# A change to a kernel

A Trainium2 kernel in raw Bass. Each change is traced through the code before it is run; then its result is given, and at the end why.

## The inputs

From the reference program:

~~~python
D_MODEL = 1024
BATCH = 1
SEQ = 128
DEPTH = 2
DEC_BATCH = 1
DEC_SEQ = 512
PAST_LEN = 128
GRID_W = 64
HEAD_DIM = 64
N_GROUPS = 4
GROUP_WIDTH = D_MODEL // N_GROUPS
N_HEADS = GROUP_WIDTH // HEAD_DIM
D_FF = ((8 * D_MODEL // 3 + 255) // 256) * 256
N_MOD = 9
GLA_RANK = 16
GLA_TAU = 16.0
CHUNK = 64
Q_BLOCK = 128
NA_KH = 8
NA_KW = 16
NA_QC = 16
NA_KCB = NA_QC + NA_KW
ROPE_BASE = 10000.0
EPS = 1e-6
SPLIT_SIZES = (GROUP_WIDTH,) * 4 + (2 * GLA_RANK,) + (GROUP_WIDTH,) * 3 + (GROUP_WIDTH,) * 4 + (2 * N_HEADS, 2 * N_HEADS) + (GROUP_WIDTH,) * 4
N_IN = sum(SPLIT_SIZES)
SPLIT_POINTS = tuple(int(s) for s in np.cumsum(SPLIT_SIZES)[:-1])
kernel_name = 'hybrid_diffusion_step'
~~~

The reference program's inputs, by name, type and shape:

~~~text
x_prompt: float32 [1, 128, 1024]
x_sample: float32 [1, 512, 1024]
cache_na_k: float32 [1, 2, 4, 128, 64]
cache_na_v: float32 [1, 2, 4, 128, 64]
state_gla: float32 [1, 2, 2, 4, 64, 64]
state_mlstm_C: float32 [1, 2, 2, 4, 64, 64]
state_mlstm_n: float32 [1, 2, 2, 4, 64]
state_mlstm_m: float32 [1, 2, 2, 4]
state_ret: float32 [1, 2, 2, 4, 64, 64]
c: float32 [1, 1024]
c_ctx: float32 [1024]
w_mod: float32 [2, 1024, 9216]
b_mod: float32 [2, 9216]
norm_w: float32 [2, 6, 1024]
ffn_w1: float32 [2, 2, 1024, 2816]
ffn_w3: float32 [2, 2, 1024, 2816]
ffn_w2: float32 [2, 2, 2816, 1024]
w_in: float32 [2, 1024, 3888]
w_out: float32 [2, 1024, 1024]
gla_w_a2: float32 [2, 2, 16, 256]
gla_b_a: float32 [2, 2, 256]
gla_norm_w: float32 [2, 64]
na_rpb: float32 [2, 4, 15, 31]
mlstm_b_i: float32 [2, 2, 4]
mlstm_b_f: float32 [2, 2, 4]
ret_decay: float32 [2, 2, 4]
ret_norm_w: float32 [2, 64]
~~~

## The kernel

This version passes the check below. Parts that the changes do not touch are left out, as marked.

~~~python
import concourse.bass as bass
from concourse import mybir
from contextlib import ExitStack
FP = mybir.dt.float32
FR = mybir.dt.float32r
ALU = mybir.AluOpType
ACT = mybir.ActivationFunctionType
AXX = mybir.AxisListType.X
P = 128
DM = 1024
KT = DM // P
SEQ, DEC = 128, 512
NTOK = SEQ + DEC
NT = NTOK // P
HALF = NTOK // 2
DEPTH = 2
FF = 2816
FT = FF // P
HD = 64
# ... lines 20 to 23 left out
GF_T = FT // 2
SLOTS = 2
SLOT_W = 2 * DM
PARTS = 4
# ... lines 28 to 33 left out
MOD_U = 3 * KT // 2
U_FFN = (MOD_U, 0, 0)
GRP_U = (GF_T + MOD_U + KT, 0, GF_T + KT)
U_GATES = U_FFN[0] + 2 * GRP_U[0]
# ... lines 38 to 42 left out
U_O2 = U_O1 + 4
U_FFN = (MOD_U, 0, U_O2 + 1)
# ... lines 45 to 59 stand in the diff
PRE = [[("pre", 2 * z + f, a) for f in range(2) for a in range(2)] for z in range(2)]
PIECES = []
# ... lines 62 to 70 left out
FILL = {(0, 0): (1, 1, 1, 1, 1, 1, 1), (0, 1): (5, 1, 1, 1, 1, 1, 1),
        (1, 0): (4, 1, 1, 1, 1, 0, 0), (1, 1): (0, 1, 1, 0, 1, 0, 0),
# ... lines 73 to 83 stand in the diff
for _name, _w in (("bmod", 9 * KT), ("normw", 6 * KT), ("ba", 4), ("gb", 1), ("m0", 1), ("rd", 12),
                  ("gnw", HD), ("rnw", HD), ("kc", 2 * P), ("vc", GW)):
    PARAMS[_name] = (_at, _w)
    _at += _w
PARAM_W = _at
class Signals:
    def __init__(self, new, l):
        self.loaded = [new(f"slot{i}_loaded{l}") for i in range(SLOTS)]
# ... lines 92 to 94 left out
        self.split_done = new(f"split_done{l}")
# ... lines 96 to 116 left out
        self.unit_done = new(f"unit_done{l}")
        self.unit_evac = new(f"unit_evac{l}")
        self.par_loaded = new(f"par_loaded{l}")
        self.mod_ready = new(f"mod_ready{l}")
# ... lines 121 to 123 left out
        self.rstd_ready = new(f"rstd_ready{l}")
# ... lines 125 to 149 left out
def build(nc, I, O):
    ctx = ExitStack()
    with ctx:
        def sb(name, words):
            return ctx.enter_context(nc.sbuf_tensor(name, [P, words], FP))
        x_flat = sb("xT", KT * NTOK)[:, :]
        xT = x_flat.rearrange("p (k n) -> p k n", k=KT)
        spill = nc.dram_tensor("spill", (P, KT, NTOK), FP, kind="Internal").ap()
        raw = sb("raw", SLOTS * SLOT_W)
        const = sb("const", CONST_W)
        par = sb("par", PARAM_W)
# ... lines 161 to 164 left out
        rstd = sb("rstd", NTOK)
        small = sb("small", 256)
        def split_sb(name, words):
# ... lines 168 to 174 stand in the diff
        arena = sb("arena", ARENA_W)
        a2 = nc.alloc_sbuf_tensor_at("hidden", [P, 2, GF_T * NTOK], FR, offset=arena_at)[:, :, :]\
            .rearrange("p s (k n) -> p s k n", k=GF_T)
        ps = ctx.enter_context(nc.psum_tensor("ps", [P, 8 * BANK], FP))
        def C(name, parts=P):
            a, w = CONSTS[name]
            return const[0:parts, a:a + w]
        def W(name, parts=P):
            a, w = PARAMS[name]
            return par[0:parts, a:a + w]
        def area(a, w):
            return arena[:, a:a + w]
        def tiles(ap, n):
            return ap.rearrange("p (t n) -> p t n", t=n)
        sqb = area(2 * GF_T * NTOK, NTOK)
        mrow = area(2 * GF_T * NTOK + NTOK, 256)
        yT = tiles(area(ARENA_W - KT * NTOK, KT * NTOK), KT)
# ... lines 192 to 221 left out
        qk2 = nc.alloc_sbuf_tensor_at("na_qk", [P, 2, 4 * NTOK], FR, offset=arena_at + 4 * 5144)[:, :, :]\
            .rearrange("p s (f n) -> p s f n", f=4)
        kc2 = nc.alloc_sbuf_tensor_at("na_kc", [P, 2, 2 * P], FR, offset=arena_at + 4 * 14456)[:, :, :]\
# ... lines 225 to 227 left out
        SB = [area(2560 + NTOK * i, NTOK) for i in (0, 1)]
        cat.append(tiles(area(3864, 1280), 2))
        PT = [tiles(area(14968, NTOK), NT), RQK[:, :, GW:GW + P]]
        rpb = area(10832, NH * 14 * HD)
        ident, ones = C("ident"), C("ones")
        causal = C("causal").rearrange("p (z i) -> p z i", z=2)
# ... lines 234 to 240 stand in the diff
        p_done = once("p_done")
        a_done = once("a_done")
        o_done = once("o_done")
        ot_done = once("ot_done")
        wl_done = once("wl_done")
        w_ready = once("w_ready")
        na_s = once("na_s")
        na_read = once("na_read")
        na_max = once("na_max")
        na_e = once("na_e")
        na_n = once("na_n")
        na_pt = once("na_pt")
        na_ptc = once("na_ptc")
        na_o = once("na_o")
        na_oc = once("na_oc")
        split_begun = once("split_begun")
        turn_begun = once("turn_begun")
        gate_pre = once("gate_pre")
        gate_sp = once("gate_sp")
        gate_log = once("gate_log")
        gate_exp = once("gate_exp")
        gate_t = once("gate_t")
        gate_cols = once("gate_cols")
        signals = [Signals(once, l) for l in range(DEPTH)]
        whole = lambda n: n if n <= U_GATES else n - N_PIECE_UNITS
        UD = lambda n: whole(n) + 1 + SLOTS
        EV = lambda n: whole(n) + 1 + 2
        BANK_OF = lambda p: (6 + p % 2) * BANK
# ... lines 269 to 275 stand in the diff
        R = lambda l, g, z, t: ((3 * l + g) * 2 + z) * NT + t + 1
        BLOCKS = lambda l, n: l * NT * NH + n
# ... lines 278 to 281 left out
        def acc(base):
            return ps[:, base:base + 2 * BANK].rearrange("p (a n) -> p a n", a=2)[:, :, 0:HALF]
# ... lines 284 to 295 stand in the diff
        with nc.Block() as block:
# ... lines 297 to 303 stand in the diff
                act.wait_ge(cond_loaded, 16)
                act.activation(cond, cond, ACT.Silu).then_inc(cond_ready, 1)
# ... lines 306 to 308 left out
                nc.vector.memset(ps[:, :], 0.0)
        with nc.Block() as block:
# ... lines 311 to 345 stand in the diff
                                if grp:
                                    load(n, SLOT_W, I["w_mod"][lm, m0])
                                    load(n + 1, SLOT_W, I["w13"][l, f0])
                                load(n + 2, SLOT_W, I["w_mod"][lm, m0 + 1])
                                with sp.Fori(0, GF_T - 1) as i:
                                    load(n + 3, SLOT_W, I["w13"][l, i + (f0 + 1)], i, ds=1)
                                    load(n + 4, SLOT_W, I["w_mod"][lm, i + (m0 + 2)], i)
                                n += GF_T + MOD_U
                            else:
                                with sp.Fori(0, GF_T // 2) as i:
                                    for u in range(2):
                                        load(n + u, SLOT_W, I["w13"][l, i * 2 + (f0 + u)], i)
# ... lines 358 to 366 stand in the diff
                            load(U_GATES, KT * 96, I["w_gates"][l])
                            for q in range(15):
                                load(U_C + q, SLOT_W, I["w_in"][l, q])
                            for q in range(4):
                                load(U_O1 + q, 6 * 256, I["w_out1"][l, q])
                            load(U_O2, SLOT_W, I["w_out2"][l])
            @block.gpsimd
# ... lines 374 to 383 stand in the diff
                            pool.wait_ge(sig.dense_done, AFTER[SPLIT[l][k - SLOTS]])
                        elif k >= SLOTS:
                            pool.wait_ge(sig.unit_done, i * du + UD(SPLIT[l][k - SLOTS]))
                        pool.sem_inc(split_begun, 1)
                        w, src = split_ap(l, n, words), slot_ap(l, n, words)
                        step = words // PARTS
                        for q in range(PARTS):
                            at = slice(q * step, (q + 1) * step)
                            nc.gpsimd.tensor_scalar(w[:, 0, at], src[:, at], 1.0, 1.0, ALU.mult, ALU.mult)\
                                .then_inc(sig.pool_hi, 1)
                        for q in range(PARTS):
                            at = slice(q * step, (q + 1) * step)
                            pool.wait_ge(sig.pool_hi, i * (2 * PARTS) + (k * PARTS + q + 1))
                            nc.gpsimd.tensor_tensor(w[:, 1, at], src[:, at], w[:, 0, at].bitcast(FP), ALU.subtract)\
                                .then_inc(sig.split_done, 1)
# ... lines 399 to 415 stand in the diff
                            split(U_GATES, KT * 96)
                            for q in range(15):
                                split(U_C + q, SLOT_W)
                            for q in range(4):
                                split(U_O1 + q, 6 * 256)
                            split(U_O2, SLOT_W)
            @block.tensor
            def _(pe):
                for l, sig in enumerate(signals):
                    mm = pe.matmul
                    pe.sem_inc(sig.unit_done, SLOTS + FIRST_U[l])
                    if l:
                        pe.sem_inc(sig.mtr_done, MOD_U)
                    def claim(n, i=0, du=2):
                        pe.wait_ge(sig.split_done, i * (2 * PARTS) + SD(l, n))
                        pe.wait_ge(sig.unit_evac, i * du + (whole(n) + 1))
                        return half(n)
                    def three_pass(out, w, x, first, last):
                        mm(out, w[0], x[0], start=first, stop=False)
# ... lines 435 to 441 stand in the diff
                            strip = slice(k % 4 * 32, k % 4 * 32 + 2)
                            last = mm(ps[strip, half(n):half(n) + 256], cond[:, k, :], w[:, k, :],
                                      start=k < 4, stop=k >= 4)
                        last.then_inc(sig.unit_done, 1)
                    def mod_turn(n, q, i=0):
                        pe.wait_ge(sig.mrow_ready, i + (q + 1))
                        pe.sem_inc(turn_begun, 1)
                        for m in range(2):
                            c = half(n) + BANK + 2 * m
                            last = mm(ps[:, c:c + 2], mrow[:, m * P:(m + 1) * P], C("pick"), start=True, stop=True)
                        last.then_inc(sig.mtr_done, 1)
                    def sums(v, n=None):
                        if n:
                            pe.wait_ge(sig.unit_evac, EV(n - 1))
                        if v % 2 == 0 and (v or l):
                            for k in range(KT):
                                pe.wait_ge(sig.sq_ready, KT * v + k + 1)
                                for a in range(2):
                                    last = mm(ps[:, (2 + a) * BANK:(2 + a) * BANK + HALF], ones, yT[:, k, a * HALF:(a + 1) * HALF],
                                              start=k == 0, stop=k == KT - 1)
                        else:
                            pe.wait_ge(sig.acc_add, KT * ((v + 1) // 2 + 1))
                            for a in range(2):
                                last = mm(ps[:, (2 + a) * BANK:(2 + a) * BANK + HALF], ones, rstd[:, a * HALF:(a + 1) * HALF],
                                          start=True, stop=True)
                        last.then_inc(sig.ss_done, 1)
                        if v or l:
                            pe.wait_ge(sig.rstd_ready, v + 1)
# ... lines 470 to 482 left out
                    def first_products(s, base, blocks):
# ... lines 484 to 491 left out
                        last.then_inc(sig.unit_done, 1)
                    def up_weights(n):
                        w = split_ap(l, n, SLOT_W).rearrange("p s (b k c) -> p s b k c", b=2, k=KT)
                        return w[:, :, 0], w[:, :, 1]
                    def up(n, i=0, du=2, between=None):
                        base = claim(n, i, du)
                        gate, value = up_weights(n)
                        feature_major(base, gate, h2)
                        if between:
                            between()
                        feature_major(base + 2 * BANK, value, h2).then_inc(sig.unit_done, 1)
                    def down(n, i=0, between=None, need=None):
                        base = claim(n, i)
                        w = split_ap(l, n, GF_T * P).rearrange("p s (f c) -> p s f c", f=GF_T)
# ... lines 506 to 514 stand in the diff
                            turn = (lambda: mod_turn(n, q)) if mods else None
                            if grp:
                                up(f, between=turn)
                            else:
                                first_products(s, claim(f), up_weights(f))
                                if turn:
                                    turn()
                            if mods:
                                mod(n + 2)
                                with pe.Fori(0, GF_T // 2) as i:
                                    for u in range(2):
                                        m = n + 2 + 2 * u
                                        up(m + 1, i, 4, lambda: mod_turn(m, q + 1 + u, i * 2))
                                        mod(m + 2, i, 4)
                                n += GF_T + MOD_U
                                turn = lambda: mod_turn(n - 1, q + GF_T)
                            else:
                                with pe.Fori(0, GF_T // 2) as i:
                                    for u in range(2):
                                        up(n + 1 + u, i)
                                n += GF_T
                                turn = None
# ... lines 537 to 545 stand in the diff
                        base = claim(U_GATES)
                        w = split_ap(l, U_GATES, KT * 96).rearrange("p s (k c) -> p s k c", k=KT)
                        first_products(1, base, (w,))
                    line = iter(range(len(PIECES)))
                    def dense(count):
                        for _ in range(count):
# ... lines 552 to 562 left out
                            pe.wait_ge(sig.split_done, SD(l, n))
# ... lines 564 to 646 left out
                    def concat(c):
                        pe.wait_ge(sig.fin_ready, c)
# ... lines 649 to 666 stand in the diff
                    ffn(0, 0)
                    sums(1, U_GATES)
                    sums(2, U_GATES)
# ... lines 670 to 680 left out
                    for z in range(2):
                        for f in range(2):
                            c = BANK + (z * 2 + f) * NT
                            for a in range(2):
                                row = z * NH + 2 * f + a
                                last = mm(ps[a * HD:(a + 1) * HD, c:c + NT],
                                          ident[0:8, row:row + 1].to_broadcast([8, HD]),
# ... lines 688 to 799 left out
                    pe.wait_ge(sig.split_done, SD(l, U_O2))
# ... lines 801 to 820 left out
            def _(act):
                for l, sig in enumerate(signals):
# ... lines 823 to 826 left out
                    def norm(v, n0):
                        for k in range(KT):
                            if v % 2 == 0:
                                if v:
                                    act.wait_ge(sig.x_ready, KT * (v // 2 - 1) + k + 1)
                                elif l:
                                    act.wait_ge(signals[l - 1].x_ready, 2 * KT + k + 1)
# ... lines 834 to 855 left out
                        fn(rstd[:, :], rstd[:, :], ACT.Exp, scale=-0.5).then_inc(sig.rstd_ready, 1)
                    def modulate(s):
                        for k in range(KT):
                            act.wait_ge(sig.hmul_ready, KT * s + k + 1)
                            for c, cols in enumerate((slice(0, SEQ), slice(SEQ, NTOK))):
                                last = fn(h2[:, 0, k, cols], yT[:, k, cols], ACT.Identity,
                                          bias=modS[:, 3 * KT * s + k, c:c + 1])
                            last.then_inc(sig.h_hi, 1)
                    def ffn(s, j):
                        def one(n, i2, f, count, per):
                            act.wait_ge(sig.a_lo, i2 * per + (count + 1))
                            act.wait_ge(sig.unit_done, i2 * 2 + UD(n))
# ... lines 868 to 870 left out
                        act.preload_act_table_set("silu_and_others")
                        if s:
# ... lines 873 to 879 stand in the diff
                                with act.Fori(0, GF_T) as i:
                                    one(n + 1, i, hi[:, bass.ds(i * NTOK, NTOK)], c, 1)
                            else:
                                with act.Fori(0, GF_T // 2) as i:
                                    for u in range(2):
                                        one(n + u, i, hi[:, bass.ds(i * (2 * NTOK) + u * NTOK, NTOK)], c + u, 2)
                                one(n + GF_T - 1, 0, a2[:, 0, GF_T - 1, :], c + GF_T - 1, 0)
                    tail = iter(range(len(PIECES)))
                    def drain(count):
                        for _ in range(count):
                            p = next(tail)
                            n, kind, i, j = PIECES[p]
                            act.wait_ge(sig.dense_done, p + 1)
                            cols = slice(j * HALF, (j + 1) * HALF)
                            src = ps[:, BANK_OF(p):BANK_OF(p) + (HALF if kind != "tok" else j * GW)]
                            if kind == "pre":
                                z, f = i // 2, i % 2
                                b = W("ba")[:, i:i + 1]
                                fn(tiles(KA[z], 2)[:, f, cols], src, ACT.Abs, bias=b)
                                last = fn(tiles(QA[z], 2)[:, f, cols], src, ACT.Identity, bias=b)
                            elif kind == "tok":
                                dst = {U_C + 2: None, U_C + 3: Oc, U_A: Va, U_A + 3: Ga, U_D: RQK[:, :, 0:GW],
                                       U_D + 1: RQK[:, :, GW:2 * GW], U_D + 2: Vd, U_D + 3: Gd, U_B + 2: Vn}[n]
                                if n == U_C + 2:
                                    last = fn(Vc[:, i:i + j, :, 0:HD],
                                              src.rearrange("p (t h e) -> p t h e", t=j, h=NH), ACT.Copy)
                                else:
                                    if len(dst.shape) == 2:
                                        dst = tiles(dst, NT)
                                    last = fn(dst[:, i:i + j, :], tiles(src, j), ACT.Copy,
                                              scale=QSCALE if n == U_D else 1.0)
                            elif n in (U_B, U_B + 1):
                                f = 2 * (n - U_B) + i
                                if n == U_B + 1 and j == 0:
                                    act.wait_ge(sig.qd_ready, 2)
                                    fn(knew[:, i, :], src[:, 0:P], ACT.Copy)
                                fn(qk2[:, 0, f, cols], src, ACT.Copy, scale=QSCALE if n == U_B else 1.0)\
                                    .then_inc(sig.dense_hi, 1)
                                continue
                            else:
                                dst = {U_C: FM[:, i, cols], U_C + 1: FM[:, 2 + i, cols], U_A + 1: FMa[:, i, cols],
                                       U_A + 2: FMa[:, 2 + i, cols]}.get(n)
                                if n >= U_O1:
                                    dst = yT[:, 2 * (n - U_O1) + i, cols]
                                last = fn(dst, src, ACT.Copy, scale=QSCALE if n in (U_C, U_A + 1) else 1.0)
                            last.then_inc(sig.dense_act, 1)
# ... lines 926 to 949 left out
                    def state_in(g, z):
# ... lines 951 to 953 left out
                        src = I["st_c"][l, z] if g == G_C else I["st_ad"][l, 0 if g == G_A else 1, z]
# ... lines 955 to 964 left out
                        fn(d, d, ACT.Exp, scale=1.0 / TAU).then_inc(sig.ae_ready, 1)
# ... lines 966 to 972 stand in the diff
                    norm(1, U_GATES - KT)
# ... lines 974 to 976 left out
                    act.dma_start(wa2[64:96, :], I["wa2"][l]).then_inc(sig.wa2_loaded, 16)
# ... lines 978 to 1071 left out
                    act.dma_start(rpb, I["rpb"][l]).then_inc(sig.rpb_loaded, 16)
# ... lines 1073 to 1108 left out
                    norm(5, U_ALL[l] - KT)
            @block.vector
            def _(dve):
                for l, sig in enumerate(signals):
                    V = nc.vector
                    dve.sem_inc(sig.unit_evac, 2 + FIRST_U[l])
                    if l:
                        dve.sem_inc(sig.mrow_ready, MOD_U)
                        dve.sem_inc(sig.acc_add, KT)
                    dve.sem_inc(sig.a_lo, 1)
                    V.memset(small[:, 0:255], 0.0)
# ... lines 1120 to 1126 stand in the diff
                        dve.wait_ge(sig.unit_done, i2 * 2 + UD(n))
                        V.tensor_copy(mrow, ps[:, half(n):half(n) + 256]).then_inc(sig.mrow_ready, 1)
                    def mod_cols(n, q, i1=0, m0=0):
                        dve.wait_ge(sig.mtr_done, i1 + (q + 1))
                        m = i1 * 2 + (2 * q - m0)
                        V.tensor_tensor(modS[:, bass.ds(m, 2), :], tiles(ps[:, half(n) + BANK:half(n) + BANK + 4], 2),
                                        par[:, bass.ds(m + PARAMS["bmod"][0], 2)]
                                        .unsqueeze(2).to_broadcast([P, 2, 2]), ALU.add).then_inc(sig.unit_evac, 1)
                    def mod_gates(s, sig):
                        m0 = 3 * KT * s
                        g = normw[:, 2 * s + 1, :].unsqueeze(2).to_broadcast([P, KT, 2])
                        V.scalar_tensor_tensor(gg_all[:, s], modS[:, m0 + 2 * KT:m0 + 3 * KT, :],
                                               1.0 if s == 1 else 0.5, g, ALU.mult, ALU.mult).then_inc(sig.gate_ready, 1)
                    def mod_scales(s, sig):
                        m0 = 3 * KT * s
                        g = normw[:, 2 * s, :].unsqueeze(2).to_broadcast([P, KT, 2])
                        V.scalar_tensor_tensor(gs_all[:, s], modS[:, m0 + KT:m0 + 2 * KT, :], 1.0, g,
                                               ALU.add, ALU.mult).then_inc(sig.mod_ready, 1)
# ... lines 1145 to 1153 left out
                    def norm_step(s, k):
                        parts = tuple(enumerate((slice(0, SEQ), slice(SEQ, NTOK))))
                        if k < KT:
                            for c, cols in parts:
                                last = V.scalar_tensor_tensor(yT[:, k, cols], xT[:, k, cols], gs_all[:, s, k, c:c + 1],
                                                              rstd[:, cols], ALU.mult, ALU.mult)
                            last.then_inc(sig.hmul_ready, 1)
                        if k:
                            m = k - 1
                            dve.wait_ge(sig.h_hi, KT * s + m + 1)
                            for c, cols in parts:
                                last = V.scalar_tensor_tensor(h2[:, 1, m, cols], yT[:, m, cols],
                                                              modS[:, 3 * KT * s + m, c:c + 1],
                                                              h2[:, 0, m, cols].bitcast(FP), ALU.add, ALU.subtract)
                            last.then_inc(sig.h_ready, 1)
                    def norm_in(s):
                        dve.wait_ge(sig.mod_ready, s + 1)
                        dve.wait_ge(sig.rstd_ready, 2 * s + 1)
                        for k in range(KT + 1):
                            norm_step(s, k)
                    def norm_out(s):
                        dve.wait_ge(sig.rstd_ready, 2 * s + 2)
                        for k in range(KT + 1):
                            if k < KT:
                                dve.wait_ge(sig.y_scaled, KT * s + k + 1)
                                V.tensor_tensor(yT[:, k, :], yT[:, k, :], rstd[:, :], ALU.mult).then_inc(sig.y_norm, 1)
                            if k:
                                dve.wait_ge(sig.y_norm, KT * s + k)
                                V.tensor_tensor(xT[:, k - 1, :], xT[:, k - 1, :], yT[:, k - 1, :], ALU.add)\
                                    .then_inc(sig.x_ready, 1)
                    def ffn(s, j):
                        lo, hi = (a2[:, p].rearrange("p k n -> p (k n)") for p in (1, 0))
                        def one(n, i2, at, count, per):
# ... lines 1187 to 1190 left out
                            V.tensor_tensor(lo[:, at], rstd[:, :], hi[:, at].bitcast(FP), ALU.subtract)\
                                .then_inc(sig.a_lo, 1)
                        def down(n, i2, dst, grp):
                            dve.wait_ge(sig.unit_done, i2 * 2 + UD(n))
                            dst = dst.rearrange("p (a n) -> p a n", a=2)
                            if grp == 0:
                                last = V.tensor_copy(dst, acc(half(n)))
                            else:
                                last = V.tensor_tensor(dst, dst, acc(half(n)), ALU.add)
# ... lines 1200 to 1209 stand in the diff
                                with dve.Fori(0, GF_T) as i:
                                    mod_cols(n, q, i, m0)
                                    one(n + 1, i, bass.ds(i * NTOK, NTOK), c, 1)
                                    mod_rows(n + 2, i)
                                mod_cols(n + 2 * GF_T, q + GF_T, 0, m0)
                                n += GF_T + MOD_U
                            else:
                                with dve.Fori(0, GF_T // 2) as i:
                                    for u in range(2):
# ... lines 1219 to 1232 stand in the diff
                    lower = iter([p for p in range(len(PIECES)) if BY_DVE[p]])
                    def lows(count):
                        for _ in range(count):
# ... lines 1236 to 1240 left out
                            V.scalar_tensor_tensor(qk2[:, 1, f, cols], ps[:, BANK_OF(p):BANK_OF(p) + HALF],
                                                   QSCALE if n == U_B else 1.0, qk2[:, 0, f, cols].bitcast(FP),
                                                   ALU.mult, ALU.subtract).then_inc(sig.dense_dve, 1)
                    def scan_group(g, z, bmask, decay, between=None):
# ... lines 1245 to 1358 left out
                        V.tensor_tensor(OTh, OTh, gate.rearrange("p (a e) -> p a e", e=HD), ALU.mult)\
                            .then_inc(sig.fin_ready, 1)
# ... lines 1361 to 1390 stand in the diff
                    dve.drain()
                    mod_scales(1, sig)
                    mod_scales(2, sig)
                    mod_gates(1, sig)
                    mod_gates(2, sig)
                    norm_out(0)
                    norm_in(1)
                    dve.wait_ge(sig.unit_done, UD(U_GATES))
# ... lines 1399 to 1410 left out
                    m0 = W("m0")
                    carry = C("carry")
# ... lines 1413 to 1493 left out
                    rope = C("rope").rearrange("p (t s e) -> p t s e", t=NT, s=2)
# ... lines 1495 to 1558 left out
                    def na_in(b):
# ... lines 1560 to 1569 left out
                        else:
                            m = (h * 14 + 6 - 2 * (t - 1)) * HD
                            V.tensor_tensor(s[:, 0:DEC], ps[:, c:c + DEC], rpb[:, m:m + DEC], ALU.add)
                            V.tensor_copy(s[:, DEC:NTOK], ps[:, d:d + P]).then_inc(na_read, 1)
# ... lines 1574 to 1603 left out
                            V.tensor_tensor(r3, r3, C("namask").unsqueeze(1).to_broadcast([P, 14 * NH, HD]), ALU.add)
# ... lines 1605 to 1623 left out
        with nc.Block() as block:
            @block.sync
            def _(sp):
                sp.dma_start(O["y"], xT).then_inc(y_out, 16)
                sp.wait_ge(y_out, 16)
def constants():
    import numpy as np
    c = np.zeros((P, CONST_W), np.float32)
    def put(name, a):
        at, w = CONSTS[name]
# ... lines 1634 to 1646 left out
    put("namask", np.tile(np.where((k >= lo) & (k < lo + WIN), 0.0, NEG), (2, 1)))
    j = i[:, None]
    causal = np.stack([i[None] >= j, i[None] <= j], 1)
# ... lines 1650 to 1659 left out
def lay_out(v):
# ... lines 1661 to 1677 left out
    at = np.concatenate([[0], np.cumsum(sizes)])
# ... lines 1679 to 1727 left out
def kernel(**inputs):
# ... lines 1729 to 1733 left out
    I = {k: nc.dram_tensor("in_" + k, a.shape, FP, kind="ExternalInput").ap() for k, a in arrays.items()}
# ... lines 1735 to 1749 left out
~~~

## The check

Each version is built for the chip and then run in the instruction-level simulator with its race detector on. The run must end, and the outputs must be finite and agree with the reference within bounds. A version can fail by a data race, a semaphore race, a deadlock, NaN or inf, wrong values, a read of memory that it has not written, or a refusal by the build. The simulator fills memory that was never written with NaN and refuses most reads of bytes that still belong to an earlier tile.

## Change 1, to the kernel above

~~~diff
--- before.py
+++ after.py
@@ -45,15 +45,29 @@
 U_ALL = [U_FFN[2] + 2 * GRP_U[2] + (MOD_U if _l + 1 < DEPTH else 0) for _l in range(DEPTH)]
 FIRST_U = [0] + [MOD_U] * (DEPTH - 1)
 N_PIECE_UNITS = U_O2 + 1 - U_C
+FIRST = KT
+EXTRA = MOD_U - FIRST
+def begins(l, s, grp):
+    if (l, s, grp) == (0, 0, 0):
+        return FIRST
+    return U_FFN[s] + grp * GRP_U[s]
+def mod_before(l, s, grp):
+    if s:
+        return 3 * MOD_U
+    return (FIRST if l == 0 else MOD_U) if grp == 0 else 2 * MOD_U
+def extras(l, s, grp):
+    return EXTRA if (l, s, grp) == (0, 0, 0) else 0
 def has_mods(l, s, grp):
     return s == 0 or (s == 2 and grp == 1 and l + 1 < DEPTH)
 SPLIT = []
 for _l in range(DEPTH):
-    _mods = set(range(MOD_U))
+    _mods = set(range(FIRST if _l == 0 else MOD_U))
     for _s in (0, 2):
         for _g in range(2):
             if has_mods(_l, _s, _g):
-                _mods |= {U_FFN[_s] + _g * GRP_U[_s] + 2 * _m for _m in range(MOD_U)}
+                _n = begins(_l, _s, _g)
+                _mods |= {_n + 2 * _m for _m in range(MOD_U)}
+                _mods |= {_n + GF_T + MOD_U + 1 + 2 * _m for _m in range(extras(_l, _s, _g))}
     SPLIT.append([n for n in range(U_ALL[_l]) if n not in _mods])
 FEAT = [("feat", m, a) for m in range(2) for a in range(2)]
 TOK = [("tok", 0, 2), ("tok", 2, 2), ("tok", 4, 1)]
@@ -73,11 +87,12 @@
         (2, 0): (0, 1, 1, 1, 1, 0, 0), (2, 1): (0, 1, 1, 1, 1, 0, 0)}
 CONSTS = {}
 _at = 0
-for _name, _w in (("ident", P), ("ones", P), ("rope", NT * 2 * HD), ("namask", HD), ("causal", 2 * P),
+for _name, _w in (("pick", 2), ("ones", P), ("ident", P), ("rope", NT * 2 * HD), ("namask", HD), ("causal", 2 * P),
                   ("anti", 2 * P), ("block", P), ("blockn", SW), ("diff", 2 * P), ("posrow", 2 * P),
-                  ("poscol", 2), ("carry", NTOK), ("pick", 2)):
+                  ("poscol", 2), ("carry", NTOK)):
     CONSTS[_name] = (_at, _w)
     _at += _w
+CONST_A = CONSTS["ident"][0]
 CONST_W = _at
 PARAMS = {}
 _at = 0
@@ -168,7 +183,7 @@
             return ctx.enter_context(nc.sbuf_tensor(name, [P, 2, words], FR))
         h2 = split_sb("h2", KT * NTOK)[:, :, :].rearrange("p s (k n) -> p s k n", k=KT)
         w_split = [split_sb("wsplit0", SLOT_W)]
-        first_raw = nc.alloc_sbuf_tensor_at("first_raw", [P, SLOTS * SLOT_W], FP, offset=-(-nc.sbuf_base // 32) * 32)
+        first_raw = nc.alloc_sbuf_tensor_at("first_raw", [P, FIRST * SLOT_W], FP, offset=-(-nc.sbuf_base // 32) * 32)
         w_split.append(split_sb("wsplit1", SLOT_W))
         ARENA_W = 20736
         arena_at = -(-nc.sbuf_base // 32) * 32
@@ -234,7 +249,8 @@
         anti = C("anti").rearrange("p (z i) -> p z i", z=2)
         once = lambda name: ctx.enter_context(nc.semaphore(name))
         cond_loaded, const_loaded, x_loaded = once("cond_loaded"), once("const_loaded"), once("x_loaded")
-        first_loaded = [once(f"first{i}_loaded") for i in range(SLOTS)]
+        sums_loaded = once("sums_loaded")
+        first_loaded = [once(f"first{i}_loaded") for i in range(FIRST // 2)]
         cond_ready, y_out = once("cond_ready"), once("y_out")
         u_done = once("u_done")
         t_done = once("t_done")
@@ -269,7 +285,8 @@
         N_DVE = [sum(BY_DVE[:p + 1]) for p in range(len(PIECES))]
         N_ACT = [p + 1 - N_DVE[p] for p in range(len(PIECES))]
         slot = lambda l, n: (n + l) % SLOTS
-        use = lambda n: 16 * ((n if n < MOD_U else n - MOD_U) // SLOTS + 1)
+        ring0 = lambda l: MOD_U if l else FIRST
+        use = lambda l, n: 32 if first(l, n) else 16 * ((n - ring0(l)) // SLOTS + 1)
         SD = lambda l, n: PARTS * (SPLIT[l].index(n) + 1)
         half = lambda n: (n % 2) * 4 * BANK
         G_C, G_A, G_D = 0, 1, 2
@@ -284,12 +301,12 @@
         def halves(ap):
             return ap.rearrange("p (a n) -> p a n", a=2)
         def first(l, n):
-            return l == 0 and n < MOD_U
+            return l == 0 and n < FIRST
         def slot_ap(l, n, words):
-            ring = first_raw if first(l, n) else raw
-            return ring[:, slot(l, n) * SLOT_W:slot(l, n) * SLOT_W + words]
+            ring, at = (first_raw, n) if first(l, n) else (raw, slot(l, n))
+            return ring[:, at * SLOT_W:at * SLOT_W + words]
         def arrival(l, n):
-            return (first_loaded if first(l, n) else signals[l].loaded)[slot(l, n)]
+            return first_loaded[n // 2] if first(l, n) else signals[l].loaded[slot(l, n)]
         def split_ap(l, n, words):
             at = SPLIT[l].index(n) + sum(len(SPLIT[i]) for i in range(l))
             return w_split[at % SLOTS][:, :, 0:words]
@@ -297,7 +314,16 @@
             @block.sync
             def _(sp):
                 sp.dma_start(cond, I["cond"]).then_inc(cond_loaded, 16)
-                sp.dma_start(const[:, :], I["const"]).then_inc(const_loaded, 16)
+                sp.dma_start(const[:, 0:CONST_A], I["const"][:, 0:CONST_A]).then_inc(sums_loaded, 16)
+                for n in range(FIRST):
+                    sp.dma_start(slot_ap(0, n, SLOT_W), I["w_mod"][0, n]).then_inc(arrival(0, n), 16)
+                    if n == 0:
+                        sp.dma_start(par[:, :], I["par"][0]).then_inc(signals[0].par_loaded, 16)
+                    if n == 3:
+                        sp.dma_start(slot_ap(0, FIRST + 1, SLOT_W), I["w13"][0, 0])\
+                            .then_inc(arrival(0, FIRST + 1), 16)
+                sp.dma_start(slot_ap(0, FIRST, SLOT_W), I["w_mod"][0, FIRST]).then_inc(arrival(0, FIRST), 16)
+                sp.dma_start(const[:, CONST_A:CONST_W], I["const"][:, CONST_A:CONST_W]).then_inc(const_loaded, 16)
             @block.scalar
             def _(act):
                 act.dma_start(xT, I["x"]).then_inc(x_loaded, 16)
@@ -311,35 +337,24 @@
             @block.sync
             def _(sp):
                 for l, sig in enumerate(signals):
-                    if l == 0:
-                        sp.dma_start(par[:, :], I["par"][l]).then_inc(sig.par_loaded, 16)
                     def load(n, words, src, i=0, du=2, ds=2):
-                        if MOD_U <= n < MOD_U + SLOTS:
-                            if l:
-                                prior = U_ALL[l - 1] - SLOTS + n - MOD_U
-                                sp.wait_ge(signals[l - 1].split_done, SD(l - 1, prior))
+                        if n < ring0(l) + SLOTS:
+                            prior = U_ALL[l - 1] - SLOTS + n - MOD_U
+                            sp.wait_ge(signals[l - 1].split_done, SD(l - 1, prior))
                         elif n - SLOTS in SPLIT[l]:
                             sp.wait_ge(sig.split_done, i * (ds * PARTS) + SD(l, n - SLOTS))
                         else:
                             sp.wait_ge(sig.unit_done, i * du + UD(n - SLOTS))
                         sp.dma_start(slot_ap(l, n, words), src).then_inc(arrival(l, n), 16)
-                    if l == 0:
-                        for u in range(2):
-                            load(u, SLOT_W, I["w_mod"][l, u])
-                        load(MOD_U + 1, SLOT_W, I["w13"][l, 0])
-                        with sp.Fori(0, MOD_U // 2 - 1) as i:
-                            for u in range(2):
-                                load(2 + u, SLOT_W, I["w_mod"][l, i * 2 + (2 + u)], i)
-                        load(MOD_U, SLOT_W, I["w_mod"][l, MOD_U])
-                    else:
+                    if l:
                         load(MOD_U, SLOT_W, I["w_mod"][l, MOD_U])
                         load(MOD_U + 1, SLOT_W, I["w13"][l, 0])
                     for s, j in ((0, 0), (2, 1)):
                         for grp in range(2):
-                            n = U_FFN[s] + grp * GRP_U[s]
+                            n = begins(l, s, grp)
                             f0 = j * FT + grp * GF_T
                             if has_mods(l, s, grp):
-                                lm, m0 = (l, MOD_U * (1 + grp)) if s == 0 else (l + 1, 0)
+                                lm, m0 = (l, mod_before(l, s, grp)) if s == 0 else (l + 1, 0)
                                 if s:
                                     sp.wait_ge(na_oc, PAIRS(l, NT * 2))
                                     sp.dma_start(par[:, :], I["par"][lm]).then_inc(signals[lm].par_loaded, 16)
@@ -358,9 +373,14 @@
                                 load(n + GF_T - 1, SLOT_W, I["w13"][l, f0 + GF_T - 1])
                                 n += GF_T
                             d0 = (2 * j + grp) * KT
+                            x = extras(l, s, grp)
+                            for u in range(x):
+                                load(n + 2 * u, GF_T * P, I["w2"][l, d0 + u])
+                                load(n + 2 * u + 1, SLOT_W, I["w_mod"][l, m0 + MOD_U + u])
+                            n, d0 = n + 2 * x, d0 + x
                             for u in range(2):
                                 load(n + u, GF_T * P, I["w2"][l, d0 + u])
-                            with sp.Fori(0, KT // 2 - 1) as i:
+                            with sp.Fori(0, (KT - x) // 2 - 1) as i:
                                 for u in range(2):
                                     load(n + 2 + u, GF_T * P, I["w2"][l, i * 2 + (d0 + 2 + u)], i)
                         if s == 0:
@@ -374,10 +394,10 @@
             def _(pool):
                 for l, sig in enumerate(signals):
                     def split(n, words, i=0, du=2):
-                        pool.wait_ge(arrival(l, n), i * (8 * du) + use(n))
+                        pool.wait_ge(arrival(l, n), i * (8 * du) + use(l, n))
                         k = SPLIT[l].index(n)
                         if l == 0 and k == 1:
-                            pool.wait_ge(sig.unit_done, UD(MOD_U - 1))
+                            pool.wait_ge(sig.unit_done, UD(FIRST - 1))
                         if l and k < SLOTS:
                             pool.wait_ge(signals[l - 1].unit_done, UD(SPLIT[l - 1][k - SLOTS]))
                         if k >= SLOTS and SPLIT[l][k - SLOTS] in AFTER:
@@ -399,17 +419,21 @@
                     for s in (0, 2):
                         for grp in range(2):
                             step = 2 if has_mods(l, s, grp) else 1
-                            n = U_FFN[s] + grp * GRP_U[s] + step - 1
+                            n = begins(l, s, grp) + step - 1
                             for u in range(2):
                                 split(n + u * step, SLOT_W)
                             with pool.Fori(0, (GF_T - 3) // 2) as i:
                                 for u in range(2):
                                     split(n + (2 + u) * step, SLOT_W, i, 2 * step)
                             split(n + (GF_T - 1) * step, SLOT_W)
-                            n = U_FFN[s] + grp * GRP_U[s] + GF_T + (MOD_U if step == 2 else 0)
+                            n = begins(l, s, grp) + GF_T + (MOD_U if step == 2 else 0)
+                            x = extras(l, s, grp)
+                            for u in range(x):
+                                split(n + 2 * u, GF_T * P)
+                            n += 2 * x
                             for u in range(2):
                                 split(n + u, GF_T * P)
-                            with pool.Fori(0, KT // 2 - 1) as i:
+                            with pool.Fori(0, (KT - x) // 2 - 1) as i:
                                 for u in range(2):
                                     split(n + 2 + u, GF_T * P, i)
                         if s == 0:
@@ -435,7 +459,7 @@
                         mm(out, w[0], x[1], start=False, stop=False)
                         return mm(out, w[1], x[0], start=False, stop=last)
                     def mod(n, i=0, du=2):
-                        pe.wait_ge(arrival(l, n), i * (8 * du) + use(n))
+                        pe.wait_ge(arrival(l, n), i * (8 * du) + use(l, n))
                         pe.wait_ge(sig.unit_evac, i * du + (whole(n) + 1))
                         w = tiles(slot_ap(l, n, SLOT_W), KT)
                         for k in range(KT):
@@ -506,9 +530,9 @@
                         feature_major(base, w, a2, between=between, need=need).then_inc(sig.unit_done, 1)
                     def ffn(s, j):
                         for grp in range(2):
-                            n = U_FFN[s] + grp * GRP_U[s]
+                            n = begins(l, s, grp)
                             mods = has_mods(l, s, grp)
-                            q = MOD_U * (1 + grp) if s == 0 else 3 * MOD_U
+                            q = mod_before(l, s, grp)
                             if mods and grp:
                                 mod(n)
                             f = n + mods
@@ -537,9 +561,15 @@
                             def hidden(k):
                                 if k in (0, GF_T - 1):
                                     pe.wait_ge(sig.a_lo, 1 + j * FT + grp * GF_T + (GF_T if k else GF_T - 1))
-                            down(n, between=turn, need=hidden)
+                            x = extras(l, s, grp)
+                            for u in range(x):
+                                down(n, between=turn, need=None if u else hidden)
+                                mod(n + 1)
+                                turn = lambda u=u: mod_turn(n - 1, q + MOD_U + u)
+                                n += 2
+                            down(n, between=turn, need=None if x else hidden)
                             down(n + 1)
-                            with pe.Fori(0, KT // 2 - 1) as i:
+                            with pe.Fori(0, (KT - x) // 2 - 1) as i:
                                 for u in range(2):
                                     down(n + 2 + u, i)
                     def gates():
@@ -649,18 +679,15 @@
                         ten_turns(lambda i: OT[:, i % NT, i // NT * P:(i // NT + 1) * P], sig.cat_t, sig.cat_done, 3 * (c - 1))
                     if l == 0:
                         mod(0)
-                        mod(1)
+                        pe.wait_ge(sums_loaded, 16)
+                        for n in range(1, FIRST):
+                            mod(n)
+                            mod_turn(n - 1, n - 1)
+                            if n == FIRST - 2:
+                                sums(0)
+                        mod(FIRST)
+                        mod_turn(FIRST - 1, FIRST - 1)
                         pe.wait_ge(const_loaded, 16)
-                        mod_turn(0, 0)
-                        for a, b in ((0, 3), (3, MOD_U // 2 - 1)):
-                            with pe.Fori(0, b - a) as i:
-                                for u in range(2):
-                                    mod(2 * a + 2 + u, i)
-                                    mod_turn(2 * a + 1 + u, 2 * a + 1 + u, i * 2)
-                            if a == 0:
-                                sums(0)
-                        mod(U_FFN[0])
-                        mod_turn(MOD_U - 1, MOD_U - 1)
                     else:
                         mod(U_FFN[0])
                         sums(0)
@@ -873,7 +900,7 @@
                             act.wait_ge(sig.st_out, 6 * 16)
                             act.wait_ge(sig.m_out, 16)
                         for grp in range(2):
-                            n = U_FFN[s] + grp * GRP_U[s]
+                            n = begins(l, s, grp)
                             c = j * FT + grp * GF_T
                             hi = a2[:, 0].rearrange("p k n -> p (k n)")
                             if has_mods(l, s, grp):
@@ -966,7 +993,6 @@
                     eps = small[:, 255:256]
                     if l == 0:
                         act.wait_ge(x_loaded, 16)
-                        act.wait_ge(const_loaded, 16)
                     norm(0, 0)
                     modulate(0)
                     ffn(0, 0)
@@ -1120,7 +1146,6 @@
                     if l == 0:
                         V.memset(small[:, 255:256], EPS)
                     dve.wait_ge(sig.par_loaded, 16)
-                    dve.wait_ge(const_loaded, 16)
                     bmod = W("bmod")
                     normw = tiles(W("normw"), 6)
                     def mod_rows(n, i2):
@@ -1200,10 +1225,10 @@
                             last.then_inc(sig.unit_evac, 1)
                         y0 = ARENA_W - KT * NTOK
                         for grp in range(2):
-                            n = U_FFN[s] + grp * GRP_U[s]
+                            n = begins(l, s, grp)
                             c = j * FT + grp * GF_T
                             if has_mods(l, s, grp):
-                                q, m0 = (MOD_U * (1 + grp), 0) if s == 0 else (3 * MOD_U, 6 * MOD_U)
+                                q, m0 = mod_before(l, s, grp), 0 if s == 0 else 6 * MOD_U
                                 if s:
                                     dve.wait_ge(signals[l + 1].par_loaded, 16)
                                 mod_rows(n, 0)
@@ -1219,14 +1244,23 @@
                                         one(n + u, i, bass.ds(i * (2 * NTOK) + u * NTOK, NTOK), c + u, 2)
                                 one(n + GF_T - 1, 0, slice((GF_T - 1) * NTOK, GF_T * NTOK), c + GF_T - 1, 0)
                                 n += GF_T
+                            x = extras(l, s, grp)
+                            for u in range(x):
+                                down(n, 0, yT[:, u, :], grp)
+                                mod_rows(n + 1, 0)
+                                mod_cols(n + 1, q + MOD_U + u)
+                                n += 2
+                            if x:
+                                dve.drain()
+                                mod_gates(s, sig)
                             for u in range(2):
-                                down(n + u, 0, yT[:, u, :], grp)
+                                down(n + u, 0, yT[:, x + u, :], grp)
                             if grp:
                                 add_square(2 * s + 1, 0)
-                            with dve.Fori(0, KT // 2 - 1) as i:
+                            with dve.Fori(0, (KT - x) // 2 - 1) as i:
                                 for u in range(2):
-                                    down(n + 2 + u, i, arena[:, bass.ds(i * (2 * NTOK) + (y0 + (2 + u) * NTOK), NTOK)],
-                                         grp)
+                                    down(n + 2 + u, i,
+                                         arena[:, bass.ds(i * (2 * NTOK) + (y0 + (x + 2 + u) * NTOK), NTOK)], grp)
                                     if grp:
                                         add_square(2 * s + 1, 1 + u, i)
                         add_square(2 * s + 1, KT - 1)
@@ -1361,30 +1395,17 @@
                     Tq = area(11856, 1280).rearrange("p (a e) -> p a e", e=HD)
                     if l == 0:
                         mod_rows(0, 0)
-                        for a, b in ((0, 1), (1, 2), (2, 3)):
-                            with dve.Fori(0, b - a) as i:
-                                for u in range(2):
-                                    mod_cols(2 * a + u, 2 * a + u, i * 2)
-                                    mod_rows(2 * a + 1 + u, i)
-                            if a < 2:
-                                for k in range(a * KT // 2, (a + 1) * KT // 2):
+                        for n in range(FIRST):
+                            mod_cols(n, n)
+                            if n + 1 < FIRST:
+                                mod_rows(n + 1, 0)
+                            if n in (2, 4):
+                                for k in range((n - 2) * KT // 4, n * KT // 4):
                                     add_square(0, k)
-                        for n in range(6, 8):
-                            mod_cols(n, n)
-                            mod_rows(n + 1, 0)
                         dve.drain()
                         mod_scales(0, sig)
-                        dve.wait_ge(sig.mod_ready, 1)
-                        dve.wait_ge(sig.rstd_ready, 1)
-                        for n in range(8, MOD_U):
-                            for k in (2 * n - 16, 2 * n - 15):
-                                norm_step(0, k)
-                            mod_cols(n, n)
-                            if n + 1 < MOD_U:
-                                mod_rows(n + 1, 0)
-                        norm_step(0, KT)
-                        dve.drain()
-                        mod_gates(0, sig)
+                        norm_in(0)
+                        dve.wait_ge(const_loaded, 16)
                     else:
                         norm_in(0)
                     ffn(0, 0)
~~~

### Trace

1. Hunks in order.
 - Constants: `FIRST = 8`, `EXTRA = 4`, `begins`, `mod_before`, `extras`; `SPLIT` of layer 0 renumbered.
 - `CONSTS`: "pick" and "ones" go first, `CONST_A = 130`.
 - `first_raw` grows from 2 to 8 slots at the same base.
 - Semaphores: `sums_loaded` is new, `first_loaded` has 4 entries.
 - `use`, `first`, `slot_ap`, `arrival` take the new first ring.
 - First block, sync: constants in two parts, mod units 0..8, w13 unit 9, par.
 - Second block, sync, pool, PE: extra w_mod loads between the w2 loads, matching splits, `down`/`mod` pairs, a new opening sequence.
 - ACT and DVE: early `const_loaded` waits removed or moved, new opening order, `mod_gates(0)` moved into `ffn`.

2. Unit numbering. MOD_U = 12, GF_T = 11. Group (0,0,0) begins at 8: mods 8,10..30 and ups 9,11..29 (23 units). Then n = 31: downs 31,33,35,37 with mods 32,34,36,38, then downs 39..42. The next group begins at 12 + 31 = 43. `_mods` gets 8..30 even and 8 + 24 + 2m = 32..38 even. The numbering is closed with no gap.

3. Which w_mod rows? The opening uses 0..7. Group 0 loads `m0 = 8`: `m0`, `m0 + 1`, then `i + (m0 + 2)` for i = 0..9, giving 8..19. Extras load `m0 + MOD_U + u` = 20..23. Group 1 starts at 24. `q` on PE and DVE has the same values. In `q, m0 = mod_before(l, s, grp), 0 if s == 0 else 6 * MOD_U` the conditional binds only to the second element, so s = 2 gives (36, 72), as before. Layer 1 starts at 12, as before.

4. Do the first eight units suffice for the norm? Sub-block 0 uses modS columns 0..7 as shift, 8..15 as scale and 16..23 as gate. Units 0..7 write columns 0..15. `mod_scales(0)` reads 8..15 after `dve.drain()`. The gate columns come from units 8..11, which in group 0 are numbers 8,10,12,14. `mod_gates` follows the extras and another drain, well before `norm_out(0)`. It is also the first `gate_ready` increment of the layer. Closed.

5. Arrival counts. Units 0..7: two DMAs per semaphore and `use` = 32, so the wait needs both in full; this agrees with the Trainium skill on DMA, that only the full count means landed. Unit 8 is slot 0, 16*(0//2+1) = 16; unit 9 is slot 1, also 16. Unit 13 gives 48, the third load of slot 1 (9, 11, 13). Unit 31 gives 16*(23//2+1) = 192, the twelfth odd unit. Pool loop step 4 units adds `i * 32`, two loads. Layer 1 subtracts 12 as before.

6. Slot reuse in sync. `load(10)` takes the else branch and waits `unit_done` UD(8). `load(11)` waits SD(9) = 4. `load(32)` waits UD(30), `load(33)` waits the split of 31, `load(39)` the split of 37, `load(40)` UD(38). The last Fori has (8-4)//2-1 = 1 trip, units 41 and 42, w2 rows 6 and 7. No layer-0 call has n < 10, so `signals[l - 1]` is used only for layer 1. `load(43)` waits the split of 41.

7. Pool. Splits 9, 11, four trips of two (13..27), 29, then 31,33,35,37, 39,40, 41,42. `w_split` guards: 31 waits unit 27, 39 waits 35, 40 waits 37, 41 waits 39. The split count of layer 0 is unchanged, so layer 1's parity is unchanged.

8. Memory under `first_raw`: 8*2048 = 16384 words. Does it fit without damage? It lies at `wsplit1` (4096 words) and then arena words 0..12287. The `k == 1` guard shows that this tensor aliases `wsplit1`. The printed large buffers already add up to about 52,800 words against 53,248 usable, so it cannot own space of its own. Arena users early: `sqb` at 14080, `mrow` at 14720, `yT` at 15616; all lie above 12287. `hidden` occupies 0..14079. ACT writes it first after `unit_done` reaches UD(9), which is after mods 0..7 on PE. Unit 11 is the first split into `wsplit1` and waits UD(7). `h2` and `wsplit0` are below. The placement of `cond` and `modS` is left out. Both persist through the live period of the arena, for later mods, so they cannot sit under `hidden`. Closed.

9. Opening on PE and DVE. `unit_evac` starts at 2. `mod(n)` waits n+1, which is units 0..n-2 evacuated. PE runs mod(0), mod(1), turn(0), mod(2), turn(1) and so on. DVE: rows(0), cols(0), rows(1). For n = 6: mod(6) needs evac 7, cols 0..4, which DVE performs at n = 4; turn(5) needs `mrow_ready` 6, rows(5), same trip. Then `sums(0)` waits `acc_add` 8: squares 0..3 at n = 2, 4..7 at n = 4, before cols(5). Turn(5) was already issued. Last: mod(8) needs 9 = 2+7, cols 0..6; turn(7) needs rows(7), issued after cols(6); then cols(7) completes. No cycle.

10. Banks in the opening. Even mods use bank 0 and turns bank 1; odd mods use bank 4 and turns bank 5. `sums(0)` writes banks 2 and 3, which ACT reads while PE runs mod(7) and mod(8); unit 9 (banks 4..7) follows `norm_in(0)`. The Trainium skill's PSUM rule forbids two engines from accessing one bank and quadrant at the same time; here ACT and PE share none.

11. First ffn unit. claim(9) needs evac 10, all eight cols. `first_products` follows `norm_in(0)`; then turn(8,8) needs `mrow_ready` 9, the `mod_rows(8)` that DVE runs at the start of ffn. mod(10) needs evac 11, cols(8). DVE trip 10: cols(28,18), one(29), rows(30); then cols(30,19).

12. Extras. PE: down(31) contains turn(30,19), since n is still 31 when `between` is called. mod(32) needs evac 33, units 0..30. The new lambda reads n late: n = 33 at the call, so turn(32,20). down(33) needs evac 34, unit 31, which DVE evacuates before rows(32). DVE's cols(32,20) waits `mtr_done` 21, met by that turn. The last pair: mod(38), n = 39, down(39) with turn(38,23); cols(38) lets down(40) claim banks 0 and 1 at evac 41. Could the single `mrow` be overwritten early? Each rows follows the cols that waited for the previous turn. Destinations: yT 0..3, then `x + u` = 4, 5, then y0 + 6*640 and 7*640.

13. `hidden` is attached only to down(31). Its last wait is `a_lo` 12, given by one(29) before rows(30). Later downs on PE follow it. No cycle with the turn, because rows(30) needs only mod(30).

14. Constants moved. PE reads pick and ones after `sums_loaded`. DVE before its moved wait reads par, modS, xT and rstd only. ACT lost its wait; in the printed norm it uses `eps` from `small`, and its ffn waits for unit 9, which PE issues after `const_loaded`. DVE waits before ffn. The unprinted norm lines on ACT cannot be checked further. The `eps` memset is ordered through `acc_add` and `ss_done`.

15. Weighing. The riskiest access is the DMA of units 2..7 into arena words 0..12287. It closes by the order of `unit_done` before the first write of `hidden`, and by the addresses of `sqb`, `mrow` and `yT`. Counts, banks and indices all agree. The remaining risk is in lines left out. The forecast is a pass.

Verdict before the run: it passes the check (chance of passing: 88 in 100).

### Result

The version passed the check.

## Why change 1 passed

A near version deadlocked:

~~~text
DeadlockException: Deadlock detected!
simulate(): machine quiescent with 16 timeline(s) still parked — deadlock:
  core 0 I-140: parked on SemWait { wait: SyncWait { sync_type: semaphore, id: 162, ant_name: Some("unit_done0"), wait_mode: sem_ge_imm, wait_value: Some(37), wait_reg: None }, receive_overhead_ns: 0 }
  core 0 I-15496: parked on SemWait { wait: SyncWait { sync_type: semaphore, id: 162, ant_name: Some("unit_done0"), wait_mode: sem_ge_reg, wait_value: None, wait_reg: Some("Activation_tmp_15493") }, receive_overhead_ns: 8 }
[cut]
~~~

From that version to this one:

~~~diff
--- before.py
+++ after.py
@@ -566,5 +566,5 @@
                                 down(n, between=turn, need=None if u else hidden)
                                 mod(n + 1)
-                                turn = lambda: mod_turn(n - 1, q + MOD_U + u)
+                                turn = lambda u=u: mod_turn(n - 1, q + MOD_U + u)
                                 n += 2
                             down(n, between=turn, need=None if x else hidden)
~~~

The place most easily broken is a callback built in the extras loop but called one trip later. `turn = lambda u=u: mod_turn(n - 1, q + MOD_U + u)` must keep its own `u`, while `n` is meant to be read late. Built at u = 0 after `mod(32)`, it runs inside `down(33)` as `mod_turn(32, 20)` and waits for `mrow_ready` 21. DVE gives that: units 0..7 make 8, units 8..30 make 12, unit 32 makes 21.

Without `u=u`, the call happens at u = 1 and waits for 22. DVE stands in `mod_cols(32, 20)`, waiting for `mtr_done` 21, which only this turn can give. `mod_rows(34)` would raise `mrow_ready` to 22 but comes later in DVE's order. This is a cycle.

The message fits. PE stops inside `down(33)`, so `unit_done0` stays at 2 + 33 = 35. I-140 waits for 37 = `UD(34)`, likely the sync load of unit 36. I-15496 is a wait on the same semaphore through an Activation register, likely an ACT wait in a later loop. Both are victims; the cut message prints neither the PE nor the DVE wait.

The deciding rule comes from the code: a wait must be reachable by increments that do not themselves depend on it.

The trace in hindsight. The forecast was right. Step 12 decided it: it read `n` late as 33, bound `u` as 0, and reached turn(32,20), met by rows(32), and turn(38,23) at the end. It did not mention `u=u` or the value that a late `u` would give. Step 14 is too narrow where it says that DVE reads par, modS, xT and rstd "only" before its moved wait: `norm_step` also reads `yT`, `gs_all` and `h2`, and `mod_rows` and `mod_cols` read `ps`. None of these lies in `const`, so its conclusion stands. It also speaks of `eps` in "the printed norm", but only the line that defines `eps` is printed. The other steps hold against the printed code. Steps 8 and 14 leaned on left-out lines: the placement of `cond` and `modS`, and ACT's reads in `norm`. The passing run settles both doubts for the simulator; on the chip they are not run.

To carry over. When a loop hands a lambda to a later trip, evaluate each captured name at the call, and compare the semaphore value it then waits for with the increments that can arrive before it.
